# A change to a kernel

A Trainium2 kernel in Tile. Each change is traced through the code before it is run; then its result is given, and at the end why.

## The inputs

From the reference program:

~~~python
D_MODEL = 1024
BATCH = 1
SEQ = 256
DEPTH = 2
GRID_W = 64
Q_BLOCK = 128
HEAD_DIM = 64
ROPE_THETA = 10000.0
RMS_EPS = 1e-6
LN_EPS = 1e-5
A_HEADS = 4
A_KV_HEADS = 2
B_HEADS = 4
NA_WIN_H = 8
NA_WIN_W = 16
C_HEADS = 4
C_NOPE = 64
C_ROPE = 32
C_V = 64
C_Q_RANK = 192
C_KV_RANK = 128
D_CH = 256
CONV_W = 31
N_BRANCH = 4
MIX_W = 256
D_FF = 2816
N_EXPERTS = 8
TOP_K = 2
D_FF_EXPERT = 3584
ALPHA = (2 * DEPTH) ** 0.25
BETA = (8 * DEPTH) ** -0.25
D_IN = ((A_HEADS + 2 * A_KV_HEADS) * HEAD_DIM + 3 * B_HEADS * HEAD_DIM
        + C_Q_RANK + C_KV_RANK + C_ROPE + 2 * D_CH + N_BRANCH * D_MODEL)
kernel_name = 'hybrid_gated_encoder_block'
~~~

The reference program's inputs, by name, type and shape:

~~~text
x: float32 [1, 256, 1024]
ln_in_g: float32 [1024]
ln_in_b: float32 [1024]
w_in: float32 [2, 1024, 6240]
a_q_norm: float32 [2, 64]
a_k_norm: float32 [2, 64]
b_rpb: float32 [2, 4, 15, 31]
c_q_norm: float32 [2, 192]
c_kv_norm: float32 [2, 128]
c_w_uq: float32 [2, 192, 384]
c_w_ukv: float32 [2, 128, 512]
d_conv_w: float32 [2, 31, 1, 256]
d_conv_b: float32 [2, 256]
d_ln_g: float32 [2, 256]
d_ln_b: float32 [2, 256]
w_branch: float32 [2, 4, 256, 1024]
w_out: float32 [2, 1024, 1024]
ln_mix_g: float32 [2, 1024]
ln_mix_b: float32 [2, 1024]
ffn_w1: float32 [1, 1024, 2816]
ffn_w3: float32 [1, 1024, 2816]
ffn_w2: float32 [1, 2816, 1024]
moe_router: float32 [1, 1024, 8]
moe_w1: float32 [1, 8, 1024, 3584]
moe_w3: float32 [1, 8, 1024, 3584]
moe_w2: float32 [1, 8, 3584, 1024]
ln_ffn_g: float32 [2, 1024]
ln_ffn_b: float32 [2, 1024]
~~~

## The kernel

This version passes the check below. Parts that the changes do not touch are left out, as marked.

~~~python
import math
from contextlib import ExitStack, nullcontext
import numpy as np
import concourse.bass as bass
import concourse.tile as tile
from concourse import mybir
from concourse.bass import ds
from concourse.masks import make_identity
F32 = mybir.dt.float32
F32R = mybir.dt.float32r
BF16 = mybir.dt.bfloat16
I32 = mybir.dt.int32
# ... lines 13 to 15 left out
AX = mybir.AxisListType
PSUM = bass.MemoryType.PSUM
D = 1024
S = 256
DEPTH = 2
GRID_W = 64
FF = 2816
NE = 8
FFE = 3584
NU = 42
ALPHA = (2 * DEPTH) ** 0.25
LN_EPS = 1e-5
RMS_EPS = 1e-6
CONV = 31
# ... lines 30 to 36 stand in the diff
K_CA, K_SA, K_CC, K_SC, K_IO, K_N = 0, 128, 256, 320, 384, 512
def _units():
    seq = []
    for l in range(DEPTH):
        for c, n in (("A", 2048), ("Bqk", 2048)):
            seq += [((c, l, u), n) for u in range(2)]
        seq.append((("Bv", l, 0), 2048))
        seq += [(("C", l, u), 1408) for u in range(2)]
        seq += [(("glu", l, u), 2048) for u in range(2)]
        for n in range(4):
            seq += [(("gate", l, n, h, u), 2048) for h in range(2) for u in range(2)]
            seq.append((("branch", l, n), 2048))
        seq += [(("out", l, h, u), 2048) for h in range(2) for u in range(2)]
        if l == 0:
            seq += [(("f1", j, u), 2048) for j in range(FF // 256) for u in range(2)]
            seq += [(("f2", j), 2048) for j in range(FF // 256)]
    place, off = {}, 0
    for k, n in seq:
        place[k] = (off, n)
        off += 128 * n
    return place, off
PLACE, PRE = _units()
def trunk(tc, A, out):
    nc = tc.nc
    ctx = ExitStack()
    pool = lambda name, **kw: ctx.enter_context(tc.tile_pool(name=name, **kw))
    cst = pool("cst", bufs=1)
    rawp = pool("raw", bufs=4)
# ... lines 65 to 70 stand in the diff
    sps = pool("sps", bufs=2, space=PSUM)
    trp = pool("trp", bufs=2, space=PSUM)
    def f(ap):
        return ap.bitcast(F32)
    def load_gb(i):
        g = lnp.tile([128, 2 * D], F32, name="gb")
        src = A["lnp"]
        nc.sync.dma_start(g, bass.AP(tensor=src.tensor, offset=src.offset + i * 2 * D, ap=[[0, 128], [1, 2 * D]]))
        return g.rearrange("p (a d) -> p a d", a=2)
    x_in = xp.tile([128, 2, D], F32, name="x")
    for t in range(2):
        nc.sync.dma_start(x_in[:, t], A["x"][t * 128:(t + 1) * 128, :])
    gb0 = load_gb(0)
# ... lines 84 to 91 stand in the diff
        raw = (pool or rawp).tile([128, 2048], F32, name="raw", tag=tag, **({"bufs": bufs} if bufs else {}))
        for i in range(parts):
            c = slice(i * n // parts, (i + 1) * n // parts)
            nc.sync.dma_start(raw[:, c], src[:, c])
        return raw
    def split(raw, n=2048):
        w = Split(n)
        for h in range(2):
            w.half(raw, h)
        return w
    class Split:
# ... lines 103 to 109 stand in the diff
            (eng or nc.vector).tensor_tensor(wl, raw[:, h * self.n:(h + 1) * self.n], f(wh), op=ALU.subtract)
        def half(self, raw, h, eng=None):
            self.high(raw, h)
            self.low(raw, h, eng)
        def at(self, a, n):
            h, a = divmod(a, self.n)
            return [w[:, a:a + n] for w in self.w[h]]
    later, ahead = [], []
    def unit(*key):
        for _ in range(5):
            if later:
                later.pop(0)()
        if ahead:
            ahead.pop(0)()
        off, n = PLACE[key]
        src = A["wpre"]
        return split(fetch(bass.AP(tensor=src.tensor, offset=src.offset + off, ap=[[n, 128], [1, n]]), n=n), n)
    def hilo(hi, lo, src, eng=None):
        nc.scalar.activation(hi, src, AF.Copy)
        (eng or nc.vector).tensor_tensor(lo, src, f(hi), op=ALU.subtract)
    def mm3(ps, ops, start, stop):
        n = len(ops)
        for q, (i, j) in enumerate(((0, 2), (0, 3), (1, 2))):
            for k, o in enumerate(ops):
                nc.tensor.matmul(ps, o[i], o[j], start=start and q == 0 and k == 0, stop=stop and q == 2 and k == n - 1)
    def rsqrt(out, var, scale, eps):
        n = out.shape[-1]
        if scale is None:
            nc.vector.tensor_scalar(out, var, eps, None, op0=ALU.add)
        else:
            nc.vector.tensor_scalar(out, var, scale, eps, op0=ALU.mult, op1=ALU.add)
# ... lines 141 to 152 left out
    def scaled(xn, gb, mean, rs):
        for h in range(2):
            c = slice(h * 512, (h + 1) * 512)
            nc.vector.scalar_tensor_tensor(xn[:, c], xn[:, c], mean, gb[:, 0, c],
                                           op0=ALU.subtract, op1=ALU.mult)
            nc.vector.scalar_tensor_tensor(xn[:, c], xn[:, c], rs, gb[:, 1, c],
                                           op0=ALU.mult, op1=ALU.add)
    class NormOfSums:
        def __init__(self, xn, gb):
            self.xn, self.gb = xn, gb
            self.half = [slice(h * 512, (h + 1) * 512) for h in range(2)]
# ... lines 164 to 185 left out
    class Residual:
        def __init__(self, x, ps, gb):
            self.x, self.ps, self.gb, self.xn, self.st = x, ps, gb, None, {}
        def half(self, t, h):
            c = slice(h * 512, (h + 1) * 512)
            xn = self.xn[:, t, c]
            nc.vector.scalar_tensor_tensor(xn, self.x[t][:, c], ALPHA, self.ps[t][h], op0=ALU.mult, op1=ALU.add)
            nc.vector.bn_stats(self.st[t][:, h], xn)
# ... lines 194 to 204 left out
    def spin(ps, n):
        for _ in range(n):
            nc.tensor.matmul(ps, ident, ident, start=True, stop=True)
    def transposed(t, src, idle=0):
        for j in range(2):
            ps = trp.tile([128, 4, 128], F32, name="tr")
# ... lines 211 to 216 left out
    def gemm_tok(keys, n, by_tile=False):
        ps = [mm.tile([128, 512], F32, name="mm") for _ in range(2)]
        per = 8 // len(keys)
        todo = []
        for u, key in enumerate(keys):
            w = unit(*key)
            todo += [(t, u, w) for t in range(2)]
            if not by_tile:
                part(todo, ps, per, n, False)
                todo = []
        part(sorted(todo, key=lambda a: a[0]), ps, per, n)
        return ps
    def part(todo, ps, per, n, by_tile=True):
        for h in (None,) if by_tile else (0, 1):
            for t, u, w in todo:
                for g in (h,) if h is not None else (0, 1):
                    ops = []
# ... lines 234 to 237 left out
    def gemm_feat(keys):
        ps = [mm.tile([128, 2, 128], F32, name="mm") for _ in range(4)]
        for u, key in enumerate(keys):
            w = unit(*key)
            for h in range(2):
                for b in range(4):
                    ops = []
# ... lines 245 to 258 left out
    def blocks(i, *shapes):
        z, off, out = zp.tile([128, 2048], F32, name="z", tag=f"z{i}"), 0, []
        for p, a, n in shapes:
            out.append(z[:p, off:off + a * n].rearrange("p (a n) -> p a n", a=a))
            off += a * n
        return out
# ... lines 265 to 289 left out
                ptp = trp.tile([128, 2, S], F32, name="tr")
# ... lines 291 to 294 left out
            yp = trp.tile([128, S], F32, name="tr")
# ... lines 296 to 299 left out
    def mixer(l, xs, gb):
        x = []
        with tc.tile_pool(name=f"mix{l}", bufs=1, reuse_waits="tile") as mp:
            with tc.manual_schedule() if l == 0 else nullcontext():
                pa = [mm.tile([128, 512], F32, name="mm") for _ in range(2)]
# ... lines 305 to 344 left out
                ps = trp.tile([128, 3, 128], F32, name="tr")
# ... lines 346 to 359 left out
            pc = gemm_tok([("C", l, 0), ("C", l, 1)], 352)
# ... lines 361 to 371 left out
                ps = trp.tile([128, 3, 128], F32, name="tr")
# ... lines 373 to 383 left out
                pq = mm.tile([128, 512], F32, name="mm")
                pk = mm.tile([128, 512], F32, name="mm")
# ... lines 386 to 409 left out
                    ps = trp.tile([128, 4, 128], F32, name="tr")
# ... lines 411 to 437 left out
            for n in range(4):
# ... lines 439 to 444 left out
                        ps = trp.tile([128, S], F32, name="tr")
# ... lines 446 to 455 left out
                        ps = trp.tile([128, S], F32, name="tr")
# ... lines 457 to 462 left out
                gate = []
                for h in range(2):
                    pg = gemm_tok([("gate", l, n, h, 0), ("gate", l, n, h, 1)], 512)
                    g = mp.tile([128, 2, 512], F32, name="gate", bufs=3)
# ... lines 467 to 478 left out
                for t in range(2):
                    for h in range(2):
                        ps = mm.tile([128, 512], F32, name="mm")
                        ops = []
# ... lines 483 to 485 left out
                        mm3(ps, ops, True, True)
                        c = slice(h * 512, (h + 1) * 512)
                        if n == 0:
                            nc.vector.tensor_tensor(merged[:, t, c], ps, gate[h][:, t], op=ALU.mult)
                        else:
                            nc.vector.tensor_tensor(gate[h][:, t], ps, gate[h][:, t], op=ALU.mult)
                            nc.vector.tensor_tensor(merged[:, t, c], merged[:, t, c], gate[h][:, t], op=ALU.add)
# ... lines 493 to 496 left out
    def swiglu(fp, ps):
        s = fp.tile([128, 256], F32, name="fs", bufs=2)
        nc.scalar.activation(s, ps[:, 0:256], AF.Silu)
        nc.vector.tensor_tensor(s, ps[:, 256:512], s, op=ALU.mult)
        return s
    def ffn(xs, gb):
        with tc.tile_pool(name="ffn", bufs=1, reuse_waits="tile") as fp:
            x = []
            for t in range(2):
                x.append(xs(t))
                transposed(t, x[t], 2)
            gt = gb()
            nj = FF // 256
            hh, hl = [], []
            z, = blocks(0, (128, 4, 512))
            for j in range(nj):
                ps = gemm_tok([("f1", j, 0), ("f1", j, 1)], 512)
                tr = trp.tile([128, 2, S], F32, name="tr")
                for t in range(2):
                    s = swiglu(fp, ps[t])
                    for i in range(2):
                        nc.tensor.transpose(tr[:, i, t * 128:(t + 1) * 128], s[:, i * 128:(i + 1) * 128], ident)
                if j < 2:
                    a, b = (z[:, i].bitcast(F32R).rearrange("p (t s) -> p t s", t=2) for i in (2 * j, 2 * j + 1))
                else:
                    a = fp.tile([128, 2, S], F32R, name="hh", bufs=nj - 2)
                    b = fp.tile([128, 2, S], F32R, name="hl", bufs=nj - 2)
                hilo(a, b, tr)
                hh.append(a)
                hl.append(b)
            po = [[mm.tile([128, 512], F32, name="mm") for _ in range(2)] for _ in range(2)]
            def second(j, t, w, k):
                tt = slice(t * 128, (t + 1) * 128)
                for h in range(2):
                    mm3(po[t][h], [(hh[j][:, k, tt], hl[j][:, k, tt], *w.at(k * D + h * 512, 512))],
                        j == 0 and k == 0, j == nj - 1 and k == 1)
            for j in range(nj - 2):
                w = unit("f2", j)
                for k, t in ((0, 0), (0, 1), (1, 0), (1, 1)):
                    second(j, t, w, k)
            ws = [(j, unit("f2", j)) for j in (nj - 2, nj - 1)]
            for t in range(2):
                for j, w in ws:
# ... lines 540 to 596 stand in the diff
            top = ep.tile(sh, F32, name="top")
            idx = ep.tile([128, 2, 8], U32, name="idx")
# ... lines 599 to 605 stand in the diff
                    ps = trp.tile([128, 4, 128], F32, name="tr")
                    for i in range(4):
                        k = 4 * j + i
                        nc.tensor.transpose(ps[:, i], x[t][:, k * 128:(k + 1) * 128], ident)
                    copies[j](xT[:, t, 4 * j:4 * j + 4], ps)
                for j in range(2):
# ... lines 612 to 618 stand in the diff
                lg = ep.tile([128, NE], F32, name="lg", bufs=2)
                nc.scalar.activation(lg, lp, AF.Copy)
                return lg
            def two(t, lg):
                nc.vector.max(top[:, t], lg)
                nc.vector.max_index(idx[:, t], top[:, t], lg)
                nc.vector.tensor_tensor(oh2[:, t], iota[:, None, 0:NE].to_broadcast([128, 2, NE]),
                                        idx[:, t, 0:2, None].to_broadcast([128, 2, NE]), op=ALU.is_equal)
                nc.vector.tensor_tensor(selb[:, t], oh2[:, t, 0], oh2[:, t, 1], op=ALU.add)
                if t:
                    nc.tensor.matmul(pp[:, 1], tri[:, 1], selb[:, 0], start=True, stop=False)
                nc.tensor.matmul(pp[:, t], tri[:, 0], selb[:, t], start=t == 0, stop=True)
# ... lines 631 to 843 stand in the diff
                for t in range(2):
                    for h in range(2):
                        c = norms[t].finish(h)
                        nc.sync.dma_start(out[t * 128:(t + 1) * 128, c], acc[t][:, c])
    def first(t):
        if t == 0:
            st_in[:] = [stats(x_in[:, i]) for i in range(2)]
        scaled(x_in[:, t], gb0, *st_in[t])
        return x_in[:, t]
    st_in = []
    xs = first
# ... lines 855 to 859 left out
    ctx.close()
def _halves(n):
    return np.concatenate([np.arange(0, n, 2), np.arange(1, n, 2)])
def _constants():
    def table(rot):
        t = np.arange(S)
# ... lines 866 to 869 left out
        ang = np.concatenate([row[:, None] * inv, col[:, None] * inv], axis=-1).astype(np.float32)
        return np.cos(ang).astype(np.float32), np.sin(ang).astype(np.float32)
    kc = np.zeros((128, K_N), np.float32)
    for rot, c0, s0 in ((64, K_CA, K_SA), (32, K_CC, K_SC)):
        cos, sin = table(rot)
        for t in range(2):
            r = slice(t * 128, (t + 1) * 128)
            kc[:, c0 + t * rot:c0 + (t + 1) * rot] = np.concatenate([cos[r], cos[r]], axis=1)
            kc[:, s0 + t * rot:s0 + (t + 1) * rot] = np.concatenate([-sin[r], sin[r]], axis=1)
    kc[:, K_IO:K_IO + 128] = np.arange(128, dtype=np.float32)[None, :]
    return kc
def _layout(inp):
# ... lines 882 to 889 left out
    for key, (off, n) in PLACE.items():
        kind = key[0]
        if kind in ("A", "Bqk", "C", "glu"):
            _, l, u = key
            rows = w_in[l, u * 512:(u + 1) * 512]
            if kind == "A":
                blk = rows[:, colA]
            elif kind == "C":
# ... lines 898 to 900 left out
        elif kind == "Bv":
            blk = w_in[key[1]][:, 1024:1280]
        elif kind == "gate":
            _, l, b, h, u = key
            c = 2144 + b * D + h * 512
            blk = w_in[l, u * 512:(u + 1) * 512, c:c + 512]
        elif kind == "branch":
            blk = w_br[key[1], key[2]]
            if key[2] == 0:
                blk = blk[np.concatenate([h * 64 + np.arange(64) for h in (0, 2, 1, 3)])]
        elif kind == "out":
            _, l, h, u = key
            blk = w_out[l, u * 512:(u + 1) * 512, h * 512:(h + 1) * 512]
        elif kind == "f1":
            _, j, u = key
            r, c = slice(u * 512, (u + 1) * 512), slice(j * 256, (j + 1) * 256)
            blk = np.concatenate([f1[r, c], f3[r, c]], axis=1)
        else:
            blk = f2[key[1] * 256:(key[1] + 1) * 256]
# ... lines 920 to 931 stand in the diff
    cvw, cvb = np.asarray(inp["d_conv_w"]), np.asarray(inp["d_conv_b"])
    dg, db = np.asarray(inp["d_ln_g"]), np.asarray(inp["d_ln_b"])
    for l in range(DEPTH):
        for h in range(4):
            sm[l, :, h * 64:(h + 1) * 64] = aq[l]
        for h in range(2):
            sm[l, :, 256 + h * 64:256 + (h + 1) * 64] = ak[l]
        sm[l, :, SM_CQ] = cq[l, :128]
        sm[l, :64, SM_CQ + 1] = cq[l, 128:]
        sm[l, :, SM_CKV] = ckv[l]
        for c in range(2):
            r = slice(c * 128, (c + 1) * 128)
# ... lines 944 to 955 left out
    rows = S // GRID_W
    tok = np.arange(S)
# ... lines 958 to 962 left out
    bias = np.full((DEPTH, 4, S, S), -1.0e30, np.float32)
    qi, ki = np.nonzero(ok)
    bias[:, :, qi, ki] = rpb[:, :, dr[qi, ki], dc[qi, ki]]
    biasB = bias.reshape(DEPTH, 4, 2, 128, S).transpose(0, 1, 3, 2, 4)
    lnp = np.stack([np.stack([np.asarray(inp[n + "_g"])[l] if l is not None else np.asarray(inp[n + "_g"]),
                              np.asarray(inp[n + "_b"])[l] if l is not None else np.asarray(inp[n + "_b"])])
                    for n, l in (("ln_in", None), ("ln_mix", 0), ("ln_ffn", 0), ("ln_mix", 1), ("ln_ffn", 1))]).reshape(-1, 2 * D)
    router = np.asarray(inp["moe_router"])[0].reshape(8, 128, NE).transpose(1, 0, 2)
    arrays = {"x": np.asarray(inp["x"])[0], "wpre": wpre, "wmoe": wmoe, "sm": sm, "cw": cw, "biasB": biasB,
              "lnp": lnp, "router": router, "kc": _constants()}
    return {k: np.ascontiguousarray(v) for k, v in arrays.items()}
def kernel(**inputs):
# ... lines 975 to 980 left out
    out = nc.dram_tensor("y", (S, D), F32, kind="ExternalOutput").ap()
# ... lines 982 to 985 left out
~~~

## The check

Each version is built for the chip and then run in the instruction-level simulator with its race detector on. The run must end, and the outputs must be finite and agree with the reference within bounds. A version can fail by a data race, a semaphore race, a deadlock, NaN or inf, wrong values, a read of memory that it has not written, or a refusal by the build. The simulator fills memory that was never written with NaN and refuses most reads of bytes that still belong to an earlier tile. Tile gives a tile its slot at its first write; tiles of one tag take their slots in the order in which the code first writes them, while other ready work may be reordered; a deadlock over slots is found when the kernel is built.

## Change 1, to the kernel above

~~~diff
--- before.py
+++ after.py
@@ -30,7 +30,6 @@
 PAD = CONV // 2
 CAP = 128
 NZ = 7
-LAG = 2
 NW = 5
 NR2 = 2
 SM_G, SM_CQ, SM_CKV, SM_CW, SM_CB, SM_LG, SM_LB, SM_N = 0, 384, 386, 387, 449, 451, 453, 455
@@ -65,6 +64,7 @@
     wp = pool("w", bufs=NW)
     xp = pool("x", bufs=2)
     lnp = pool("ln", bufs=1)
+    xhp = pool("xhl", bufs=1)
     zp = pool("z", bufs=1)
     small = pool("small", bufs=2)
     mm = pool("mm", bufs=4, space=PSUM)
@@ -84,8 +84,8 @@
     iota = cst.tile([128, 128], F32, name="iota")
     ident = cst.tile([128, 128], F32, name="ident")
     make_identity(nc, ident)
-    xh = cst.tile([128, 2, 8, 128], F32R, name="xh")
-    xl = cst.tile([128, 2, 8, 128], F32R, name="xl")
+    xh = xhp.tile([128, 2, 8, 128], F32R, name="xh")
+    xl = xhp.tile([128, 2, 8, 128], F32R, name="xl")
     nhalf = cst.tile([128, 16], F32, name="nhalf")
     nc.vector.memset(nhalf, -0.5)
     def fetch(src, pool=None, tag="raw", bufs=None, n=2048, parts=1):
@@ -103,7 +103,8 @@
         def __init__(self, n=2048):
             self.n, self.w = n // 2, []
         def high(self, raw, h):
-            self.w.append([wp.tile([128, 1024], F32R, name=k)[:, :self.n] for k in ("wh", "wl")])
+            w = wp.tile([128, 2, 1024], F32R, name="w")
+            self.w.append([w[:, i, :self.n] for i in range(2)])
             nc.scalar.activation(self.w[h][0], raw[:, h * self.n:(h + 1) * self.n], AF.Copy)
         def low(self, raw, h, eng=None):
             wh, wl = self.w[h]
@@ -540,57 +541,80 @@
                     for k in range(2):
                         second(j, t, w, k)
             return Residual(x, po, gt)
-    order = []
-    for j in range(FFE // 256 + LAG):
-        order += [2 * j, 2 * j + 1] * (j < FFE // 256) + [28 + j - LAG] * (j >= LAG)
     moe_raw = []
+    PE = mybir.EngineType.PE
     def moe_fetch(n):
-        return fetch(A["wmoe"][0, order[n]], zp, f"z{n}")
+        return fetch(A["wmoe"][0, n], zp, f"z{n}")
+    def second_tasks(b):
+        nk = FFE // 128
+        seq = []
+        if b == 1:
+            for k in range(nk):
+                seq += [(k, h, 0, (k + 2 * h) % 4) for h in range(2)]
+        elif b == 2:
+            for k in range(nk):
+                seq += [(k, h, r, (r + 2 * (h + k)) % 4) for h in range(2) for r in range(2)]
+        elif b == 3:
+            for k in range(0, nk, 2):
+                seq += [(k, 0, 0, 0), (k, 0, 1, 1), (k, 0, 2, 2), (k, 1, 2, 3),
+                        (k + 1, 0, 0, 0), (k, 1, 0, 1), (k, 1, 1, 2), (k + 1, 0, 1, 3),
+                        (k + 1, 1, 1, 0), (k + 1, 1, 0, 1), (k + 1, 0, 2, 2), (k + 1, 1, 2, 3)]
+        else:
+            for k in range(nk):
+                seq += [(k, h, r, r) for h in range(2) for r in range(4)]
+        at = {}
+        for i, (k, h, r, q) in enumerate(seq):
+            at.setdefault((h, q), []).append(i)
+        first = {v[0] for v in at.values()}
+        last = {v[-1] for v in at.values()}
+        return [(*t, i in first, i in last) for i, t in enumerate(seq)]
+    TASKS = {b: second_tasks(b) for b in range(1, 5)}
+    BINS = {b: [[next(r for _, h_, r, q_, _, _ in TASKS[b] if (h_, q_) == (h, q)) for q in range(4)] for h in range(2)]
+            for b in TASKS}
     def moe(xs, gb):
         with tc.tile_pool(name="moe", bufs=1, reuse_waits="tile") as ep:
-            nj = FFE // 256
             src = A["wmoe"]
             ready = {}
             count = [0]
-            places = [(zp, f"z{n}", None) for n in range(NZ)] + [(rawp, "raw", None)] * 4 + [(ep, "raw2", NR2)] * NR2
-            first_places = list(places)
+            places = [(zp, f"z{n}", None) for n in range(NZ)] + [(rawp, "raw", None)] * 4
+            places += [(xhp, "xh", None), (xhp, "xl", None)]
+            places += [(wp, "w", None)] * NW + [(ep, "raw2", NR2)] * NR2
+            early = NZ + 4
+            first_places = [p for p in places]
             places[1:1] = [(lnp, "gb", None), (xp, "x", None)]
             ring = len(places)
-            def prefetch(i, p, tag, n):
-                ready[0, order[i]] = fetch(src[0, order[i]], p, tag, n)
+            order = []
+            for e in range(NE):
+                order += [(e, n) for n in range(8)] + [(e - 1, n) for n in (40, 41) if e]
+                order += [(e, n) for n in range(8, 40)]
+                order += [(e, n) for n in (40, 41) if e == NE - 1]
+            nxt = [0]
+            def fetch_next():
+                n = nxt[0]
+                nxt[0] += 1
+                e, i = order[n]
+                if n < NZ:
+                    ready[e, i] = moe_raw[n]
+                elif n < len(first_places):
+                    ready[e, i] = fetch(src[e, i], *first_places[n])
+                else:
+                    if places[count[0] % ring][1] == "gb" and n > len(order) - 40:
+                        count[0] += 1
+                    ready[e, i] = fetch(src[e, i], *places[count[0] % ring], parts=2 if n >= len(order) - 2 else 1)
+                    count[0] += 1
             def block(e, i):
-                if (e, i) in ready:
-                    return ready.pop((e, i))
-                late = e * NU + order.index(i) - NE * NU
-                if places[count[0] % ring][1] == "gb" and late > -36:
-                    count[0] += 1
-                raw = fetch(src[e, i], *places[count[0] % ring], parts=2 if late >= -2 else 1)
-                count[0] += 1
-                return raw
-            for n in range(NZ, ring - 2):
-                prefetch(n, *first_places[n])
-            prefetch(len(first_places), ep, "ey", None)
-            for n in range(NZ):
-                ready[0, order[n]] = moe_raw[n]
-            first_parts = []
-            steps = [(e, i) for e in range(NE) for i in order]
-            raws, parts = {}, {}
-            def high(n, h):
-                if h == 0:
-                    raws[n], parts[n] = block(*steps[n]), Split()
-                parts[n].high(raws[n], h)
-            def low(n, h, eng=None):
-                parts[n].low(raws[n], h, eng)
-            def half(q, eng=None):
-                high(q // 2, q % 2)
-                low(q // 2, q % 2, eng)
+                while (e, i) not in ready:
+                    fetch_next()
+                return ready.pop((e, i))
+            for n in range(early):
+                fetch_next()
             rt = ep.tile([128, 8, NE], F32, name="rt")
             nc.sync.dma_start(rt, A["router"])
             tri = ep.tile([128, 2, 128], BF16, name="tri")
             nc.vector.memset(tri, 1.0)
             nc.gpsimd.affine_select(tri[:, 0], tri[:, 0], pattern=[[1, 128]], compare_op=ALU.is_gt, fill=0.0,
                                     base=0, channel_multiplier=-1)
-            xT = ep.tile([128, 2, 8, 128], F32, name="rxT", tag="xe")
+            xT = ep.tile([128, 2, 8, 128], F32, name="rxT", tag="ey")
             sh = [128, 2, NE]
             pos = ep.tile(sh, F32, name="pos")
             selb = ep.tile(sh, BF16, name="selb")
@@ -599,7 +623,6 @@
             oh2 = ep.tile([128, 2, 2, NE], F32, name="oh2")
             pp = sps.tile([128, 2, NE], F32, name="s")
             x, lps = [], []
-            flat = lambda a, t: a[:, t].rearrange("p k c -> p (k c)")
             def logits(t, copies):
                 lps.append(sps.tile([NE, 128], F32, name="s"))
                 for j in range(2):
@@ -612,7 +635,7 @@
                     for k in range(4 * j, 4 * j + 4):
                         nc.tensor.matmul(lps[t], rt[:, k], xT[:, t, k], start=k == 0, stop=k == 7)
             def by_token(t):
-                lgT = ep.tile([NE, 128], F32, name="lgT", tag="fs", bufs=2)
+                lgT = ep.tile([NE, 128], F32, name="lgT", tag="fs", bufs=4)
                 nc.scalar.activation(lgT, lps[t], AF.Copy)
                 lp = trp.tile([128, NE], F32, name="tr")
                 nc.tensor.transpose(lp, lgT, ident[0:NE, 0:NE])
@@ -631,213 +654,260 @@
             def place(t):
                 nc.vector.scalar_tensor_tensor(pos[:, t], pp[:, t], 1.0, selb[:, t], op0=ALU.add, op1=ALU.mult)
             def places_of(e, off, oh=None, ts=(0, 1)):
-                oh = ep.tile([128, 2, 256], F32R, name="ohe") if oh is None else oh
+                oh = ep.tile([128, 2, 128], F32, name="oh", bufs=2) if oh is None else oh
                 for t in ts:
-                    for i in range(2):
-                        nc.vector.tensor_scalar(oh[:, t, i * 128:(i + 1) * 128], iota, off + 1.0,
-                                                pos[:, t, e + i:e + i + 1], op0=ALU.add, op1=ALU.is_equal)
+                    nc.vector.tensor_scalar(oh[:, t], iota, off + 1.0, pos[:, t, e:e + 1], op0=ALU.add, op1=ALU.is_equal)
                 return oh
-            pw = mm.tile([128, 512], F32, name="mm")
+            def gather(oh):
+                xe = ep.tile([128, 8, 128], F32, name="xe", bufs=2)
+                for j in range(2):
+                    ps = trp.tile([128, 4, 128], F32, name="tr")
+                    for i in range(4):
+                        k = 4 * j + i
+                        for t in range(2):
+                            nc.tensor.matmul(ps[:, i], x[t][:, k * 128:(k + 1) * 128], oh[:, t], start=t == 0, stop=t == 1)
+                    if j:
+                        nc.scalar.activation(xe[:, 4:8], ps, AF.Copy)
+                    else:
+                        nc.vector.tensor_copy(xe[:, 0:4], ps)
+                return xe
             scopy = lambda dst, src: nc.scalar.activation(dst, src, AF.Copy)
+            most = ep.tile([128, 1], F32, name="most")
+            mosti = ep.tile([128, 1], I32, name="mosti")
+            arm = ep.tile([128, NE], F32, name="arm")
+            armi = ep.tile([128, NE], I32, name="armi")
+            cnt = ep.tile([128, NE], F32, name="cnt")
             region = ExitStack()
             region.enter_context(tc.manual_schedule())
-            half(0)
             for t in range(2):
                 xs.begin(t)
-            high(0, 1)
-            high(1, 0)
             x.append(xs(0))
             x.append(xs(1))
-            scopy(flat(xh, 0), x[0])
             logits(0, (scopy, scopy))
             lg0 = by_token(0)
             logits(1, (scopy, nc.vector.tensor_copy))
-            nc.vector.tensor_tensor(flat(xl, 0), x[0], f(flat(xh, 0)), op=ALU.subtract)
             two(0, lg0)
-            spin(pw[:, 0:128], 2)
             place(0)
             oh = places_of(0, 0, ts=(0,))
-            scopy(flat(xh, 1), x[1])
             lg1 = by_token(1)
-            low(0, 1)
-            spin(pw[:, 0:128], 2)
             two(1, lg1)
-            spin(pw[:, 0:128], 2)
             place(1)
             places_of(0, 0, oh, (1,))
-            nc.vector.tensor_tensor(flat(xl, 1), x[1], f(flat(xh, 1)), op=ALU.subtract)
-            low(1, 0)
-            for q in range(3, NW):
-                half(q)
+            pc = sps.tile([128, NE], F32, name="s")
             for t in range(2):
-                nc.scalar.mul(x[t], x[t], ALPHA)
+                nc.tensor.matmul(pc, tri[:, 1], selb[:, t], start=t == 0, stop=t == 1)
+            nc.vector.tensor_copy(cnt, pc)
+            nc.vector.tensor_scalar(arm, cnt, 32.5, None, op0=ALU.is_gt)
+            for c in (64.5, 96.5):
+                nc.vector.scalar_tensor_tensor(arm, cnt, c, arm, op0=ALU.is_gt, op1=ALU.add)
+            nc.vector.tensor_copy(armi, arm)
+            nc.vector.tensor_reduce(most, cnt, axis=AX.X, op=ALU.max)
+            nc.vector.tensor_copy(mosti, most)
+            xe = gather(oh)
             gate = ep.tile(sh, F32, name="egate")
             w2 = ep.tile([128, 2], F32, name="rw2")
             w1 = ep.tile([128, 2], F32, name="rw1")
-            acc = x
             sums = ep.tile([128, 2, 2], F32, name="sums")
-            def weights(*_):
-                nc.vector.tensor_scalar(w1, w2, 1.0, None, op0=ALU.add)
-                nc.vector.reciprocal(w1, w1)
-                nc.vector.tensor_tensor(w2, w2, w1, op=ALU.mult)
-                for t in range(2):
-                    nc.vector.tensor_scalar(gate[:, t], oh2[:, t, 0], w1[:, t:t + 1], None, op0=ALU.mult)
-                    nc.vector.scalar_tensor_tensor(gate[:, t], oh2[:, t, 1], w2[:, t:t + 1], gate[:, t],
-                                                   op0=ALU.mult, op1=ALU.add)
-            def gather(xe, oh, ks):
-                for k in ks:
-                    ps = mm.tile([128, 2, 256], F32, name="mm")
-                    for b, a in enumerate((xh, xl)):
-                        for t in range(2):
-                            nc.tensor.matmul(ps[:, b], a[:, t, k], oh[:, t], start=t == 0, stop=t == 1)
-                    if k % 2:
-                        nc.scalar.activation(xe[:, k], ps, AF.Copy)
-                    else:
-                        nc.vector.tensor_copy(xe[:, k], ps)
-            new_xe = lambda: ep.tile([128, 8, 2, 256], F32R, name="xe")
+            acc = [ep.tile([128, D], F32, name="acc", bufs=2) for _ in range(2)]
+            nc.vector.tensor_tensor(w2, top[:, :, 1], top[:, :, 0], op=ALU.subtract)
+            nc.scalar.activation(w2, w2, AF.Exp)
+            nc.vector.tensor_scalar(w1, w2, 1.0, None, op0=ALU.add)
+            nc.vector.reciprocal(w1, w1)
+            nc.vector.tensor_tensor(w2, w2, w1, op=ALU.mult)
+            for t in range(2):
+                nc.vector.tensor_scalar(gate[:, t], oh2[:, t, 0], w1[:, t:t + 1], None, op0=ALU.mult)
+                nc.vector.scalar_tensor_tensor(gate[:, t], oh2[:, t, 1], w2[:, t:t + 1], gate[:, t],
+                                               op0=ALU.mult, op1=ALU.add)
+            for t in range(2):
+                nc.scalar.mul(acc[t], x[t], ALPHA)
+            region.close()
+            _, sel = nc.values_load_multi_w_load_instructions(armi[0:1, 0:NE], engines=[PE], min_val=0, max_val=3)
+            over = nc.values_load(mosti[0:1, 0:1], min_val=0, max_val=S)
             class Expert:
                 def __init__(self, e, oh, xe, inner=False):
                     self.e, self.oh, self.xe, self.inner = e, oh, xe, inner
-                    self.s0 = (e % 2) * 128
-                    self.ps, self.s, self.h, self.py = {}, {}, {}, None
-                def first(self, j, u, w):
-                    if u == 0:
-                        self.ps[j] = mm.tile([128, 512], F32, name="mm")
-                    c = slice(self.s0, self.s0 + 128)
-                    for h in range(2):
-                        ops = []
-                        for i in range(2 * h, 2 * h + 2):
-                            k = 4 * u + i
-                            ops.append((self.xe[:, k, 0, c], self.xe[:, k, 1, c], *w.at(i * 512, 512)))
-                        mm3(self.ps[j], ops, u == 0 and h == 0, u == 1 and h == 1)
-                def act(self, j):
-                    self.s[j] = swiglu(ep, self.ps.pop(j))
-                def turn(self, j):
-                    s = self.s.pop(j)
-                    tr = trp.tile([128, 2, 128], F32, name="tr")
-                    for i in range(2):
-                        nc.tensor.transpose(tr[:, i], s[:, i * 128:(i + 1) * 128], ident)
-                    h = ep.tile([128, 2, 2, 128], F32R, name="eh", bufs=3)
-                    hilo(h[:, 0], h[:, 1], tr)
-                    self.h[j] = h
-                def turn_places(self):
-                    tr = trp.tile([128, 2, 128], F32, name="tr")
-                    for t in range(2):
-                        nc.tensor.transpose(tr[:, t], f(self.oh[:, t, self.s0:self.s0 + 128]), ident)
-                    self.ohT = (zp if self.inner else ep).tile([128, 2, 128], F32R, name="ohT",
-                                                               tag=f"z{NZ - 1}" if self.inner else "ohT")
-                    nc.scalar.activation(self.ohT, tr, AF.Copy)
-                def second(self, j, w):
-                    if j == 0:
-                        self.py = [sps.tile([128, 512], F32, name="s") for _ in range(2)]
-                    h = self.h.pop(j)
-                    for k in range(2):
-                        for half in range(2):
-                            mm3(self.py[half], [(h[:, 0, k], h[:, 1, k], *w.at(k * D + half * 512, 512))],
-                                j == 0 and k == 0, j == nj - 1 and k == 1)
+                    self.ps, self.s, self.tr, self.h, self.w, self.py = {}, {}, {}, {}, {}, None
+                def blocks(self, *ns):
+                    for n in ns:
+                        if self.inner:
+                            self.w[n] = fetch(src[self.e, n], zp, f"z{n % NZ}")
+                        else:
+                            self.w[n] = block(self.e, n)
+                def arms(self, *fns):
+                    if self.inner:
+                        for fn in fns:
+                            fn(4)
+                    else:
+                        for a in tc.Switch({PE: sel[self.e]}, 4):
+                            for fn in fns:
+                                fn(a + 1)
+                def quad_places(self, q):
+                    self.ps[q] = [mm.tile([128, 512], F32, name="mm") for _ in range(4 if q < 3 else 2)]
+                def quad(self, q, lo=0, hi=8):
+                    def products(b):
+                        for k in range(lo, hi):
+                            if q < 3:
+                                w = self.w[8 * q + k]
+                                todo = [(self.ps[q][r][32 * c:32 * c + 32], r, w[:, c * 512:(c + 1) * 512])
+                                        for r in range(b) for c in range(4)]
+                            else:
+                                w = self.w[24 + k // 2]
+                                o = k % 2 * 1024
+                                todo = []
+                                for r in range(b):
+                                    for c in range(2):
+                                        g = 2 * (r % 2) + c
+                                        todo.append((self.ps[q][r // 2][32 * g:32 * g + 32], r,
+                                                     w[:, o + c * 512:o + (c + 1) * 512]))
+                            for ps, r, wc in todo:
+                                nc.tensor.matmul(ps, self.xe[:, k, 32 * r:32 * r + 32], wc, start=k == 0, stop=k == 7)
+                    return products
+                def act(self, q):
+                    self.s[q] = []
+                    for ps in self.ps.pop(q):
+                        s = ep.tile([128, 256], F32, name="fs", bufs=4)
+                        nc.scalar.activation(s, ps[:, 0:256], AF.Silu)
+                        nc.vector.tensor_tensor(s, ps[:, 256:512], s, op=ALU.mult)
+                        self.s[q].append(s)
+                def turn_places(self, q):
+                    self.tr[q] = [trp.tile([128, 2, 2, 128], F32, name="tr") for _ in range(2 if q < 3 else 1)]
+                def turn(self, q):
+                    def products(b):
+                        for r in range(b if q < 3 else (b + 1) // 2):
+                            for i in range(2):
+                                nc.tensor.transpose(self.tr[q][r // 2][:, r % 2, i], self.s[q][r][:, i * 128:(i + 1) * 128],
+                                                    ident)
+                    return products
+                def turned(self, q):
+                    self.s.pop(q)
+                    self.h[q] = []
+                    for i, tr in enumerate(self.tr.pop(q)):
+                        h = ep.tile([128, 2, 2, 128], F32, name="eh", bufs=4)
+                        if i:
+                            nc.vector.tensor_copy(h, tr)
+                        else:
+                            nc.scalar.activation(h, tr, AF.Copy)
+                        self.h[q].append(h)
+                def second_places(self):
+                    self.py = [sps.tile([128, 512], F32, name="s") for _ in range(2)]
+                def second(self, q):
+                    def products(b):
+                        n = 8 if q < 3 else 4
+                        for k, half, r, g, first, last in TASKS[b]:
+                            if not 8 * q <= k < 8 * q + n:
+                                continue
+                            c, f_ = k // 2 % 4, k % 2
+                            if q < 3:
+                                i, cc = r, 32 * c
+                            else:
+                                i, cc = r // 2, 32 * (2 * (r % 2) + c)
+                            w = self.w[28 + k // 2]
+                            o = f_ * D + half * 512
+                            nc.tensor.matmul(self.py[half][32 * g:32 * g + 32],
+                                             self.h[q][i // 2][:, i % 2, f_, cc:cc + 32], w[:, o:o + 512],
+                                             start=first, stop=last)
+                    return products
+                def where_places(self):
+                    self.wtr = trp.tile([128, 2, 2, 128], F32, name="tr")
+                def where(self, b):
+                    for half in range(2):
+                        for t in range(2):
+                            for g in range(4):
+                                r = BINS[b][half][g]
+                                nc.tensor.matmul(self.wtr[32 * g:32 * g + 32, half, t], self.oh[:, t, 32 * r:32 * r + 32],
+                                                 ident, start=True, stop=True)
+                def wheres(self):
+                    self.ohT = ep.tile([128, 2, 2, 128], F32R, name="ohT")
+                    nc.scalar.activation(self.ohT, self.wtr, AF.Copy)
                 def evacuate(self):
-                    inner = self.inner
-                    self.y = ep.tile([128, 2, D], F32R, name="ey", tag="raw2" if inner else "ey", **({"bufs": NR2} if inner else {}))
+                    self.y = ep.tile([128, 2, D], F32R, name="ey", tag="ey")
                     for h in range(2):
                         c = slice(h * 512, (h + 1) * 512)
                         hilo(self.y[:, 0, c], self.y[:, 1, c], self.py[h])
                 def add(self, *parts):
                     for t, h in parts or ((0, 0), (0, 1), (1, 0), (1, 1)):
                         c = slice(h * 512, (h + 1) * 512)
-                        ps = mm.tile([128, 512], F32, name="mm")
-                        nc.tensor.matmul(ps, self.ohT[:, t], self.y[:, 0, c], start=True, stop=False)
-                        nc.tensor.matmul(ps, self.ohT[:, t], self.y[:, 1, c], start=False, stop=True)
+                        ps = trp.tile([128, 512], F32, name="tr")
+                        nc.tensor.matmul(ps, self.ohT[:, h, t], self.y[:, 0, c], start=True, stop=False)
+                        nc.tensor.matmul(ps, self.ohT[:, h, t], self.y[:, 1, c], start=False, stop=True)
                         nc.vector.scalar_tensor_tensor(acc[t][:, c], ps, gate[:, t, self.e:self.e + 1], acc[t][:, c],
                                                        op0=ALU.mult, op1=ALU.add, accum_out=sums[:, t, h:h + 1])
-            xe = new_xe()
-            nc.vector.tensor_tensor(w2, top[:, :, 1], top[:, :, 0], op=ALU.subtract)
-            nc.scalar.activation(w2, w2, AF.Exp)
-            gather(xe, oh, range(8))
-            weights()
-            region.close()
-            pc = sps.tile([128, NE], F32, name="s")
-            for t in range(2):
-                nc.tensor.matmul(pc, tri[:, 1], selb[:, t], start=t == 0, stop=t == 1)
-            most = ep.tile([128, 1], F32, name="most")
-            nc.vector.tensor_reduce(most, pc, axis=AX.X, op=ALU.max)
-            mosti = ep.tile([128, 1], I32, name="mosti")
-            nc.vector.tensor_copy(mosti, most)
-            over = nc.values_load(mosti[0:1, 0:1], min_val=0, max_val=S)
-            after = {}
-            def at(n, fn, *args):
-                after.setdefault(n, []).append((fn, args))
-            def next_pair(e):
-                box[0] = (places_of(e, 0), None)
-            def next_xe(ks):
-                o, x2 = box[0]
-                if x2 is None:
-                    x2 = new_xe()
-                    box[0] = (o, x2)
-                gather(x2, o, ks)
-            box = [None]
-            ex, done = {}, NW
-            n0 = len(order)
             with tc.manual_schedule():
-                for n, (e, i) in enumerate(steps):
-                    if n % n0 == 0:
-                        if e % 2 == 0 and e:
-                            oh, xe = box[0]
-                        ex[e] = Expert(e, oh, xe)
-                        at(n + 4, ex[e].turn_places) if e == 0 else None
-                        if e:
-                            p = ex.pop(e - 1)
-                            for q, a in enumerate(((0, 0), (0, 1), (1, 0), (1, 1))):
-                                at(n + 1 + q, p.add, a)
-                            at(n + 4, ex[e].turn_places)
-                        if e % 2 and e + 1 < NE:
-                            at(n + 8, next_pair, e + 1)
-                            at(n + n0 - 3, next_xe, (0, 1, 2))
-                            at(n + n0 - 2, next_xe, (3, 4, 5))
-                            at(n + n0 - 1, next_xe, (6, 7))
-                    x_ = ex[e]
-                    if i < 28:
-                        x_.first(i // 2, i % 2, parts.pop(n))
-                        if i % 2:
-                            x_.act(i // 2)
-                            at(n + (2 if i < 27 else 1), x_.turn, i // 2)
-                    else:
-                        x_.second(i - 28, parts.pop(n))
-                        if i == NU - 1:
-                            x_.evacuate()
-                    if i == 28 + nj - 3:
-                        for fn, args in after.pop(n, ()):
-                            fn(*args)
-                    end = min(done + 2, 2 * n + 2 + NW, 2 * len(steps), 2 * n + 6 if (e, i) == (NE - 1, 26) else 9999)
-                    while done < end:
-                        half(done)
-                        done += 1
-                    for fn, args in after.pop(n, ()):
-                        fn(*args)
-                    if n == len(steps) - 20:
+                last = None
+                for e in range(NE + 1):
+                    x_ = None
+                    if e < NE:
+                        x_ = Expert(e, oh, xe)
+                        x_.blocks(*range(8))
+                        x_.quad_places(0)
+                        x_.arms(x_.quad(0))
+                    if last:
+                        last.blocks(40, 41)
+                        last.arms(last.second(3))
+                        last.evacuate()
+                    if e == NE:
+                        break
+                    x_.act(0)
+                    if e + 1 < NE:
+                        oh = places_of(e + 1, 0)
+                    x_.blocks(*range(8, 16))
+                    x_.quad_places(1)
+                    x_.turn_places(0)
+                    x_.arms(x_.quad(1), x_.turn(0))
+                    x_.turned(0)
+                    x_.act(1)
+                    if last:
+                        last.add()
+                    x_.second_places()
+                    x_.blocks(*range(16, 24), *range(28, 32))
+                    x_.quad_places(2)
+                    x_.turn_places(1)
+                    x_.arms(x_.quad(2), x_.turn(1), x_.second(0))
+                    x_.turned(1)
+                    x_.act(2)
+                    if e + 1 < NE:
+                        xe = gather(oh)
+                    x_.blocks(*range(24, 28), *range(32, 36))
+                    x_.quad_places(3)
+                    x_.turn_places(2)
+                    x_.where_places()
+                    x_.arms(x_.quad(3), x_.turn(2), x_.where, x_.second(1))
+                    x_.turned(2)
+                    x_.wheres()
+                    x_.act(3)
+                    x_.blocks(*range(36, 40))
+                    x_.turn_places(3)
+                    x_.arms(x_.second(2), x_.turn(3))
+                    x_.turned(3)
+                    if e == NE - 1:
                         gt = gb()
-                ex[NE - 1].add((0, 0), (0, 1))
+                    last = x_
+                last.add((0, 0), (0, 1))
                 with tc.If(over > CAP):
-                    for g in range(0, NE, 2):
-                        oh, xe = places_of(g, CAP), new_xe()
-                        gather(xe, oh, range(8))
-                        for e in (g, g + 1):
-                            x_ = Expert(e, oh, xe, inner=True)
-                            x_.turn_places()
-                            for i in order:
-                                w = split(fetch(src[e, i], zp, f"z{i % (NZ - 1)}"))
-                                if i < 28:
-                                    x_.first(i // 2, i % 2, w)
-                                    if i % 2:
-                                        x_.act(i // 2)
-                                        x_.turn(i // 2)
-                                else:
-                                    x_.second(i - 28, w)
-                            x_.evacuate()
-                            x_.add()
+                    for e in range(NE):
+                        oh = places_of(e, CAP)
+                        x_ = Expert(e, oh, gather(oh), inner=True)
+                        x_.where_places()
+                        x_.where(4)
+                        x_.wheres()
+                        x_.second_places()
+                        for q in range(4):
+                            x_.quad_places(q)
+                            for k in range(8 if q < 3 else 4):
+                                x_.blocks(8 * q + k)
+                                x_.quad(q, *((k, k + 1) if q < 3 else (2 * k, 2 * k + 2)))(4)
+                            x_.act(q)
+                            x_.turn_places(q)
+                            x_.turn(q)(4)
+                            x_.turned(q)
+                            x_.blocks(*range(28 + 4 * q, 28 + 4 * q + (4 if q < 3 else 2)))
+                            x_.second(q)(4)
+                        x_.evacuate()
+                        x_.add()
             with tc.manual_schedule():
                 norms = [NormOfSums(acc[t], gt) for t in range(2)]
                 norms[0].spread(sums[:, 0])
-                ex[NE - 1].add((1, 0), (1, 1))
+                last.add((1, 0), (1, 1))
                 norms[1].spread(sums[:, 1])
                 for t in range(2):
                     norms[t].gain()
@@ -920,12 +990,13 @@
         kt = blk.shape[0] // 128
         wpre[off:off + 128 * n] = blk.reshape(kt, 128, -1).transpose(1, 0, 2).reshape(-1)
     m1, m3, m2 = (np.asarray(inp[k])[0] for k in ("moe_w1", "moe_w3", "moe_w2"))
-    nj = FFE // 256
     wmoe = np.empty((NE, NU, 128, 2048), np.float32)
-    g = wmoe[:, :28].reshape(NE, nj, 2, 128, 4, 2, 256)
+    g = wmoe[:, :24].reshape(NE, 3, 8, 128, 4, 2, 256)
+    g3 = wmoe[:, 24:28].reshape(NE, 4, 128, 2, 2, 2, 256)
     for i, m in enumerate((m1, m3)):
-        g[:, :, :, :, :, i, :] = m.reshape(NE, 2, 4, 128, nj, 256).transpose(0, 4, 1, 3, 2, 5)
-    wmoe[:, 28:] = m2.reshape(NE, nj, 2, 128, D).transpose(0, 1, 3, 2, 4).reshape(NE, nj, 128, 2048)
+        g[:, :, :, :, :, i] = m[:, :, :3072].reshape(NE, 8, 128, 3, 4, 256).transpose(0, 3, 1, 2, 4, 5)
+        g3[:, :, :, :, :, i] = m[:, :, 3072:].reshape(NE, 4, 2, 128, 2, 256).transpose(0, 1, 3, 2, 4, 5)
+    wmoe[:, 28:] = m2.reshape(NE, 14, 2, 128, D).transpose(0, 1, 3, 2, 4).reshape(NE, 14, 128, 2048)
     sm = np.zeros((DEPTH, 128, SM_N), np.float32)
     aq, ak = np.asarray(inp["a_q_norm"])[:, hv], np.asarray(inp["a_k_norm"])[:, hv]
     cq, ckv = np.asarray(inp["c_q_norm"]), np.asarray(inp["c_kv_norm"])
~~~

### Trace

1. Hunks in order.
 - Constants: `LAG` goes.
 - Pools: `xhp` (bufs=1) now holds `xh` and `xl`. They are [128,2,8,128] F32R, 8 KiB per partition each, and leave `cst`.
 - `Split.high`: one `w` tile [128,2,1024] (8 KiB) replaces two 4 KiB tags. Five slots hold 40 KiB before and after.
 - Task tables: `second_tasks`, `TASKS` and `BINS` are new.
 - Prefetch: a new ring over `z*`, `raw`, `gb`, `x`, `xh`, `xl`, `w` and `raw2`.
 - Router: `lgT` gets bufs=4, `rxT` takes tag `ey`, and `oh` becomes [128,2,128] F32, bufs=2.
 - Gather: runs on `trp`, tag `tr`, straight from `x`.
 - Counts: `cnt`, `arm` and `armi` choose one of four arms through `tc.Switch`.
 - `Expert`: rewritten by quads over `mm` (4), `trp` (2) and `sps` (2).
 - Main loop and overflow loop: rewritten.
 - Host: `wmoe` has a new layout.

2. Weight layout. Blocks 0 to 23 are 3 quads × 8 k-tiles, each 4×(256+256) = 2048 columns. Blocks 24 to 27 hold two k-tiles of 1024 columns. `quad` reads `8 * q + k` with columns `c * 512`, and `24 + k // 2` with `o = k % 2 * 1024`. m2 keeps 14 blocks from 28, read as `28 + k // 2`. The widths agree: 3·1024 + 512 = 3584.

3. Are the arm numbers right? A count of 64 passes only 32.5, so arm 1 and b=2, which covers 64 slots. A count of 97 gives b=4. The counts are sums of 0/1 bf16 values in fp32, exact, and `min_val=0, max_val=3` fits.

4. Does `BINS` give one r per (half, quadrant)?
 - b=1 has only r=0.
 - b=2 uses (r + 2(h+k)) % 4, so r = g % 2.
 - b=3, h=0: q0 r0, q1 r1, q2 r2, q3 r1 (the last only for odd k). For h=1: q0 r1, q1 r0, q2 r1, q3 r2.
 - b=4 has r = q.
 Each pair keeps one r. `first` is set per (h, q), and a `first_mm` clears only the bank × quadrants it writes, as the Trainium skill's PSUM page states, so four groups in four quadrants of one `py` bank do not wipe each other.

5. SBUF growth in `ep`. Old: `xe` 16, `ohe` 2, `eh` 6, `fs` 2, `ohT` 1 = 27 KiB. New: `xe` 2×4, `oh` 2×1, `eh` 4×2, `fs` 4×1, `ohT` 2, `acc` 2×4 = 32 KiB. Growth is about 5 KiB plus small tiles. The full total cannot be formed, because other pools' lines are left out, so nothing is concluded about space.

6. PSUM pools. The printed lines give `mm` bufs=4, `sps` bufs=2 and `trp` bufs=2. That is 8 banks, all that exist; `trp` has no third slot and the diff does not alter it.

7. `tr` tiles, expert 0, in loop order.
 - Quad 1: `turn_places(0)` names two tiles. `turn(0)` writes `tr[0][0]` in arm b=1 and `tr[0][1]` from arm b=3. `turned(0)` copies both to `eh` after the switch and frees them. Two slots suffice.
 - `last.add()` is skipped for expert 0.
 - Quad 2: `turn_places(1)` again names two, and `turned(1)` frees both. Two suffice.
 - `gather(oh)` for expert 1 writes two `tr` tiles, copied at once to `xe`. Two suffice.

8. Quad 3 differs. The lines are
 `x_.turn_places(2)`
 `x_.where_places()`
 `x_.arms(x_.quad(3), x_.turn(2), x_.where, x_.second(1))`
 `x_.turned(2)`
 `x_.wheres()`.
 `turn_places(2)` makes `range(2 if q < 3 else 1)`, two tiles for q=2. `where_places` makes `self.wtr = trp.tile([128, 2, 2, 128], F32, name="tr")`, a third with the same name and so the same tag. Each is 2·2·128·4 = 2048 bytes, a whole bank.

9. Can one of the three be free before the third is first written? In traced order:
 - Arm 0 (b=1): `turn(2)` writes `tr[2][0]` (slot 1), then `where` writes `wtr` (slot 2).
 - Arm 1 (b=2): the same two tiles are written.
 - Arm 2 (b=3): `turn` reaches r=2, and `self.tr[q][r // 2]` with r // 2 = 1 is the first write of `tr[2][1]`, which needs a third slot.
 The reader of `tr[2][0]` is the copy in `turned(2)`, after the whole switch. The reader of `wtr` is the activation in `wheres()`, later still. Neither slot can be released before the arm that needs one.

10. Could reordering separate them? The writes all lie inside the switch and the readers all lie outside it, with the block inside `tc.manual_schedule()`. A conditional block is scheduled as one unit, so the copy of `turned(2)` cannot move between `turn` and `where`. Were slots instead claimed in `tile()` order, `tr[2][0]` and `tr[2][1]` would fill both slots and `wtr` would be the one waiting, with the same cycle. The first write of the third tile waits for a release that itself waits for the switch.

11. Does the overflow path share this? There `where_places`, `where(4)` and `wheres()` finish before any `turn_places`, so it does not. The cycle belongs to the main loop and is there at e=0, whatever the data.

12. Another fault would be met only at run time. `act(0)` reads every tile of `self.ps.pop(q)`, four of them, in full. In arm b=2 only r = 0 and 1 were written, so `ps[2]` and `ps[3]` still hold bytes of earlier `mm` tiles. `turned` likewise copies all of `tr[1]`. Average load is 256·2/8 = 64 rows, so b of 2 or 3 is to be expected. The garbage is dropped later, as `turn` and `second` use r < b only, but the read itself stands. This would be a refused read if the kernel ever ran.

13. Weighing. The three-tiles-in-two-slots cycle in `trp` is certain on every schedule and is found when the kernel is built. The stale reads of step 12 need a run, so they come second. SBUF growth stays open but small. The forecast is a slot deadlock over tag `tr` at quad 3 of expert 0.

Verdict before the run: it deadlocks (chance of passing: 4 in 100).

### Result

The version was refused by the build.

~~~text
ValueError: Not enough space for pool "moe" with 57.46875 kb per partition, max_allocated=0 in MemoryType.SB. There was 53.03125 kb per partition left
  Pool allocated at kernel.py:575
  line 1054, in kernel: trunk(tc, aps, out)
  line 930, in trunk: ctx.close()
~~~

## Trying a fix

The message says that pool `moe` needs 57.46875 kb and 53.03125 are left: 4.4375 too many. The printed tiles give, in KiB: `raw2` 16, `ey` 8, `fs` 4, `xe` 8, `oh` 2, `eh` 8, `ohT` 2, `acc` 8, so 56, plus small tiles. The `acc` line, with `xe` and `eh` at more bufs, sets it off. A repair must free 4.4375; `NR2 = 1` frees 8, and at most 16 streamed blocks are live while 21 ring places remain. Printed faults behind it: steps 7 to 9 (three `tr` tiles, two slots); step 12, where `ps` and `tr` need an initial write; and inner `ey` and `ohT`, whose single slots `last` holds until `last.add((1, 0), (1, 1))` after the `If`.

~~~diff
--- before.py
+++ after.py
@@ -32,5 +32,5 @@
 NZ = 7
 NW = 5
-NR2 = 2
+NR2 = 1
 SM_G, SM_CQ, SM_CKV, SM_CW, SM_CB, SM_LG, SM_LB, SM_N = 0, 384, 386, 387, 449, 451, 453, 455
 K_CA, K_SA, K_CC, K_SC, K_IO, K_N = 0, 128, 256, 320, 384, 512
@@ -744,4 +744,6 @@
                 def quad_places(self, q):
                     self.ps[q] = [mm.tile([128, 512], F32, name="mm") for _ in range(4 if q < 3 else 2)]
+                    for ps in self.ps[q]:
+                        nc.vector.memset(ps, 0.0)
                 def quad(self, q, lo=0, hi=8):
                     def products(b):
@@ -772,4 +774,6 @@
                 def turn_places(self, q):
                     self.tr[q] = [trp.tile([128, 2, 2, 128], F32, name="tr") for _ in range(2 if q < 3 else 1)]
+                    for tr in self.tr[q]:
+                        nc.vector.memset(tr, 0.0)
                 def turn(self, q):
                     def products(b):
@@ -871,17 +875,17 @@
                     x_.quad_places(3)
                     x_.turn_places(2)
-                    x_.where_places()
-                    x_.arms(x_.quad(3), x_.turn(2), x_.where, x_.second(1))
+                    x_.arms(x_.quad(3), x_.turn(2), x_.second(1))
                     x_.turned(2)
-                    x_.wheres()
                     x_.act(3)
                     x_.blocks(*range(36, 40))
                     x_.turn_places(3)
-                    x_.arms(x_.second(2), x_.turn(3))
+                    x_.where_places()
+                    x_.arms(x_.second(2), x_.turn(3), x_.where)
                     x_.turned(3)
+                    x_.wheres()
                     if e == NE - 1:
                         gt = gb()
                     last = x_
-                last.add((0, 0), (0, 1))
+                last.add()
                 with tc.If(over > CAP):
                     for e in range(NE):
@@ -908,5 +912,4 @@
                 norms = [NormOfSums(acc[t], gt) for t in range(2)]
                 norms[0].spread(sums[:, 0])
-                last.add((1, 0), (1, 1))
                 norms[1].spread(sums[:, 1])
                 for t in range(2):
~~~

The pool falls to 49.46875 kb, under 53.03125. `tr[3]` and `wtr` fill exactly the two `trp` slots after `turned(2)` has freed both; all of `last.add()` now precedes the overflow block, so `ey` and `ohT` are free there. The memsets make every byte that `act` and `turned` read a written one. The risks are the shorter ring, waits on tiles shared by four `tc.Switch` arms, and the left-out lines that place `x`, which no run has yet reached. Chance of passing: 60 in 100.

The patched version passed the check.

The run confirms the whole patch, not any one hunk, and not on a chip. It cures the space fault. `xe` did get a second buffer, but its tile is smaller and its tag fell from 16 to 8 KiB, so it did not help to set off the fault; `fs` and `ohT` did, besides `acc` and `eh`. Given up: one `raw2` place and the last two adds' place after the `If`; the memsets also run where the arm taken writes every tile. Separate new slots for the inner `ey` and `ohT` would not fit: they need 10 KiB, and 3.5625 are left. The code before the change put the inner `ey` in tag `raw2` and the inner `ohT` in a `z` tag; doing so again might have kept those adds, but no run tests it.

## Why change 1 failed

A pool must fit in what its partition has left; the rule is the message's. Before the change pool "moe" held 52.375 KiB, so about 0.66 KiB was spare, and that small margin protected these lines. Growth is 5.09375 KiB, of which `arm`, `armi` and `cnt` make up the last 96 bytes. Outside the pool nothing printed grows: `xh` and `xl` only move to `xhp`, and five `w` slots hold 40 KiB as before.

On a chip. The build refuses this version, so no program exists and nothing reaches a chip.

The trace in hindsight. Step 5 went wrong at "so nothing is concluded about space". The exact total does need the left-out lines, but the printed lines give a lower bound, and that is enough. The step counted the growth correctly as about 5 KiB, then dropped it, and step 13 called it "small", so the verdict named a deadlock where the build refused the version for space.

The printed tiles outside "moe" sum to 168 KiB: `raw` 32, `w` 40, `x` 16, `gb` 8, `xhp` 16, `z` 56. `iota`, `ident` and `nhalf` add 1.0625. With "moe" as changed that is 226.53 KiB, above the 224 KiB the Trainium skill's SBUF page gives per partition. The sum before the change is 221.44; it passed, so the page's 208 KiB usable was not the limit applied.

Step 13's deadlock "certain on every schedule" was not reached by a run, and neither was step 12's stale read. The patched version removes the conditions for both, so its pass proves neither. Step 11 cleared the overflow path for `tr` alone and did not look at `ey` and `ohT`.

To carry over. When a change adds tiles or raises `bufs` in a pool of a nearly full kernel, sum that pool and the printed outer pools in bytes, even when some lines are missing. A lower bound above 224 KiB per partition already decides the case.
